# A change to a kernel

A Trainium2 kernel in raw Bass. Each change is traced through the code before it is run; then its result is given, and at the end why.

## The inputs

From the reference program:

~~~python
D_MODEL = 1024
BATCH = 1
SEQ = 256
DEPTH = 2
HEAD_DIM = 64
BRANCH_WIDTH = D_MODEL // 2
MIX_WIDTH = 2 * BRANCH_WIDTH
IN_WIDTH = 4 * MIX_WIDTH
N_HEADS_A = BRANCH_WIDTH // (2 * HEAD_DIM)
N_HEADS_B = BRANCH_WIDTH // HEAD_DIM
N_HEADS_C = BRANCH_WIDTH // HEAD_DIM
N_HEADS_D = BRANCH_WIDTH // HEAD_DIM
DIL_PAIRS = ((128, 1), (512, 4), (2048, 16))
MOBA_BLOCK = 256
MOBA_TOPK = 3
MOBA_CHUNK = 32
Q_BLOCK = 128
N_EVEN = (DEPTH + 1) // 2
N_ODD = DEPTH // 2
EPS = 1e-6
NEG_INF = -1e30
kernel_name = 'hybrid_diff_dilated_moba_stickbreak'
_drawn_inputs = setup_inputs
def setup_inputs(seed: int = 0) -> dict:
    key = jax.random.key(seed)
    ks = jax.random.split(key, 15)
    f32 = jnp.float32
    def nrm(k, shape, sd):
        return jax.random.normal(k, shape, f32) * sd
    return {
        'x': nrm(ks[0], (BATCH, SEQ, D_MODEL), 1.0),
        'c': nrm(ks[1], (BATCH, D_MODEL), 1.0),
        'norm_w': 1.0 + nrm(ks[2], (DEPTH, D_MODEL), 0.02),
        'w_mod': nrm(ks[3], (DEPTH, D_MODEL, 3 * D_MODEL), 0.5 * D_MODEL ** -0.5),
        'b_mod': nrm(ks[4], (DEPTH, 3 * D_MODEL), 0.02),
        'w_in': nrm(ks[5], (DEPTH, D_MODEL, IN_WIDTH), D_MODEL ** -0.5),
        'w_out': nrm(ks[6], (DEPTH, MIX_WIDTH, D_MODEL), MIX_WIDTH ** -0.5),
        'a_q_norm': 1.0 + nrm(ks[7], (N_EVEN, HEAD_DIM), 0.02),
        'a_k_norm': 1.0 + nrm(ks[8], (N_EVEN, HEAD_DIM), 0.02),
        'a_lambda': nrm(ks[9], (N_EVEN, 4, HEAD_DIM), 0.1),
        'a_subln': 1.0 + nrm(ks[10], (N_EVEN, 2 * HEAD_DIM), 0.02),
        'b_q_norm': 1.0 + nrm(ks[11], (N_EVEN, HEAD_DIM), 0.02),
        'b_k_norm': 1.0 + nrm(ks[12], (N_EVEN, HEAD_DIM), 0.02),
        'c_q_norm': 1.0 + nrm(ks[13], (N_ODD, HEAD_DIM), 0.02),
        'c_k_norm': 1.0 + nrm(ks[14], (N_ODD, HEAD_DIM), 0.02),
    }
def setup_inputs(seed=0):
    import zlib
    import numpy as np
    out = dict(_drawn_inputs(seed))
    spreads = {}
    factors = {'norm_w': 8.0,
     'b_mod': 3.503,
     'a_q_norm': 8.0,
     'a_k_norm': 8.0,
     'a_lambda': 8.0,
     'a_subln': 8.0,
     'b_q_norm': 8.0,
     'b_k_norm': 8.0,
     'c_q_norm': 8.0,
     'c_k_norm': 8.0}
    for name, (base, spread) in spreads.items():
        noise = np.random.default_rng([zlib.crc32(name.encode()), seed]).standard_normal(out[name].shape)
        drawn = base * np.exp(spread * noise) if base else spread * noise
        out[name] = __import__('jax').numpy.asarray(drawn.astype(out[name].dtype))
    for name, factor in factors.items():
        out[name] = (out[name] * factor).astype(out[name].dtype)
    return out
~~~

## The kernel

This version passes the check below. Parts that the changes do not touch are left out, as marked.

~~~python
import math
from contextlib import ExitStack
import concourse.bass as bass
from concourse import mybir
F32 = mybir.dt.float32
F32R = mybir.dt.float32r
BF16 = mybir.dt.bfloat16
ALU = mybir.AluOpType
ACT = mybir.ActivationFunctionType
AX = mybir.AxisListType
P = 128
D = 1024
S = 256
LAYERS = 2
KB = D // P
HD = 64
# ... lines 17 to 20 left out
CH = 512
RAW = 10
PIECES = 6
MAPW = 384
K1, Q1, V1, K2, Q2, V2, G1, G2, O0, O1 = range(10)
W_GROUP = (1, 0, 2, 5, 4, 6, 3, 7)
STEPS = 80
# ... lines 28 to 41 left out
FIRST, LAST = [], []
# ... lines 43 to 60 left out
    layer, h = divmod(n, PIECES_OF)
# ... lines 62 to 70 left out
FIRST_SPLITS = [n for n in range(len(FIRST)) if hi_at(n) < 0]
# ... lines 72 to 78 left out
def frees(layer, c, side):
    return FREED[freed_by_scalar(layer, c)].index((layer, c, side)) + 1
def before_in_bank(layer, c, side):
    was = [(la, cc) for la, cc, s in ((la, cc, s) for la in range(LAYERS) for cc in range(10) for s in (side,))
           if RING[la][cc] == RING[layer][c] and (la, cc) < (layer, c)]
    return (*was[-1], side) if was else None
TURN_QK = [{K1: (22, 23), Q1: (24, 25), K2: (36, 37), Q2: (43, 44)}, {K1: (10, 11), Q1: (18, 19)}]
PAIRS = 12
PAIR_AT = [27 + 4 * j for j in range(4)] + [46 + 4 * j for j in range(4)] + [STEPS + 21 + 4 * j for j in range(4)]
# ... lines 88 to 98 stand in the diff
    return [j for j in range(PAIRS) if PAIR_AT[j] + lag == STEPS * layer + g]
def group(j):
    return j // 4
def pv_lag(j):
    return 5 if group(j) == 0 else 6
def sticks_at(layer, g, lag=0):
    m, r = divmod(g - lag - STICK_AT, 2)
    return [m] if layer == 1 and r == 0 and 0 <= m < 8 else []
def turned_at(layer, g):
    out = [("qk", layer, c, s) for c, at in TURN_QK[layer].items() for s in range(2) if at[s] == g]
    out += [("subln", i) for i in range(2) if layer == 0 and SUBLN_AT[i] == g]
# ... lines 110 to 130 stand in the diff
    return sum(mixed_by_scalar(k) == mixed_by_scalar(key) for k in MIXED[:MIXED.index(key) + 1])
R_C, R_NORM, R_BMOD = 0, KB, KB + LAYERS * KB
R_QK = R_BMOD + LAYERS * 3 * KB
R_SUBLN = R_QK + 6
ROWS = R_SUBLN + 1
C_ID, C_TRI, C_NEG = (P * i for i in range(3))
# ... lines 137 to 139 left out
V_A, V_B, V_NW = 0, 2 * KB, 4 * KB
V_QK = 6 * KB
V_SUBLN = V_QK + 6
V_CACT = V_SUBLN + 1
V_TMP = V_CACT + KB
# ... lines 145 to 154 stand in the diff
        def bank(name):
            return ctx.enter_context(nc.psum_tensor(name, [P, 512], F32))
        def sem(name):
            return ctx.enter_context(nc.semaphore(name))
        raw = sb("raw", [P, RAW, 2, CH])
        w_hi = sb("w_hi", [P, PIECES, 2, CH], F32R)
        w_lo = sb("w_lo", [P, PIECES, 2, CH], F32R)
        hy_hi = sb("hy_hi", [P, KB + 4, S], F32R)
        hy_lo = sb("hy_lo", [P, KB + 4, S], F32R)
        xs = sb("xs", [P, 2, D])
# ... lines 165 to 167 left out
        val = sb("val", [P, 2, 2, CH])
        sq = sb("sq", [P, 2, CH])
        qn = sb("qn", [P, 2, CH])
        gt = sb("gt", [P, 2, CH])
        logits = sb("logits", [P, 2, MAPW])
# ... lines 173 to 179 stand in the diff
        exact = sb("exact", [P, 2, P], F32R)
        rows = sb("rows", [P, P])
# ... lines 182 to 188 stand in the diff
        n_ms = sb("n_ms", [P, 2, 16])
        n_y = sb("n_y", [P, 2, 16])
        n_t = sb("n_t", [P, 2, 16])
        x_ms = sb("x_ms", [P, 4])
        x_y = sb("x_y", [P, 2])
        x_t = sb("x_t", [P, 2])
        lam = logits[:, :, :].rearrange("p a b -> p (a b)")[:, 0:4 * HD].rearrange("p (i d) -> p i d", i=4)
        ident, tri, neg = (cst[:, o:o + P] for o in (C_ID, C_TRI, C_NEG))
        dist, causal, dilated = (cst[:, o:o + S] for o in (C_DIST, C_CAUSAL, C_DIL))
# ... lines 198 to 204 stand in the diff
        mixed = bank("mixed")
        sticks = score + [turned]
# ... lines 207 to 225 stand in the diff
        bias_a, bias_ok = sem("bias_a"), sem("bias_ok")
        score_ok, logit_ok, exp_ok, prob_ok = (sem(n) for n in ("score_ok", "logit_ok", "exp_ok", "prob_ok"))
        stick_ok, d_abs, d_exp, d_ln, d_sp, d_hi, sp_ok, d_tri, d_a = (
            sem(n) for n in ("stick_ok", "d_abs", "d_exp", "d_ln", "d_sp", "d_hi", "sp_ok", "d_tri", "d_a"))
        g_abs, g_exp, g_ln, g_sig, g_gate = (sem(n) for n in ("g_abs", "g_exp", "g_ln", "g_sig", "g_gate"))
# ... lines 231 to 241 stand in the diff
            return raw[:, place[key] % RAW, :, :]
        def wait_raw(eng, key):
            eng.wait_ge(raw_full[place[key] % RAW], 16 * (place[key] // RAW + 1))
        def wait_step(eng, at):
            eng.wait_ge(step_ok, at + 1)
        def wait_turned(eng, key):
            eng.wait_ge(turn_ok, TURNED.index(key) + 1)
        def wait_mixed(eng, key):
            eng.wait_ge(mix_ok, MIXED.index(key) + 1)
        block = ctx.enter_context(nc.Block())
        @block.sync
        def _(sp):
            sp.dma_start(rows[:, :], vectors).then_inc(vec_in, 16)
            sp.dma_start(cst[:, C_ID:C_ID + P], consts[:, C_ID:C_ID + P]).then_inc(id_in, 16)
            sp.dma_start(xs[:, :, :], x[0].rearrange("(t p) f -> p t f", p=P)).then_inc(x_in, 16)
            for i, key in enumerate(loads):
# ... lines 258 to 280 stand in the diff
                             xs[:, t, c * CH:(c + 1) * CH]).then_inc(stored, 16)
            sp.wait_ge(stored, 64)
        @block.scalar
        def _(act):
            act.preload_act_table_set("natural_log_exp_and_others")
            def rms_seed(ms, y0, t, ln_sem, seed_sem, seed2_sem, n):
                nc.scalar.activation(y0, ms, ACT.Ln, bias=v[:, V_EPS:V_EPS + 1]).then_inc(ln_sem, 1)
                act.wait_ge(ln_sem, n)
                nc.scalar.activation(y0, y0, ACT.Exp, scale=-0.5).then_inc(seed_sem, 1)
                act.wait_ge(seed_sem, n)
                nc.scalar.activation(t, y0, ACT.Square).then_inc(seed2_sem, 1)
            def split_hi(n):
                wait_raw(act, ("w", n))
                if n >= PIECES:
# ... lines 295 to 328 stand in the diff
            def take_turned(key):
                wait_turned(act, key)
                if key[0] == "qk":
# ... lines 332 to 335 left out
                    nc.scalar.activation(to[:, grp, :, s * P:(s + 1) * P],
                                         turned[:, :].rearrange("p (a s) -> p a s", a=4), ACT.Copy,
                                         scale=v[:, w_col:w_col + 1]).then_inc(turn_act, 1)
                elif key[0] == "subln":
                    i = key[1]
                    nc.scalar.activation(y[:, 2 * i:2 * i + 2, :], turned[:, :].rearrange("p (a s) -> p a s", a=2),
                                         ACT.Copy, scale=v[:, V_SUBLN:V_SUBLN + 1]).then_inc(turn_act, 1)
                elif key[0] == "probs":
                    _, j, o = key
                    if j >= 2:
# ... lines 346 to 353 stand in the diff
                    if group(j) == 0:
                        nc.scalar.activation(y_tok[:, j, :, :], mixed[:, 0:S].rearrange("p (t d) -> p t d", t=2),
                                             ACT.Copy).then_inc(mix_act, 1)
                    else:
                        blk = j if group(j) == 1 else j - 8
                        nc.scalar.activation(y[:, blk, :], mixed[:, 0:S], ACT.Copy).then_inc(mix_act, 1)
                elif key[0] == "stick":
                    wait_mixed(act, key)
                    nc.scalar.activation(y[:, 4 + key[1], :], mixed[:, 0:S], ACT.Copy).then_inc(mix_act, 1)
            def exp_map(j, o):
# ... lines 364 to 369 left out
                for tile, cs in enumerate((slice(0, P), slice(P, MAPW))):
                    i = nc.scalar.activation(probs[:, M % 4, cs], logits[:, M % 2, cs], ACT.Exp, scale=-1.0,
                                             bias=st[:, tile:tile + 1], accum_out=st[:, 2 + tile:3 + tile])
# ... lines 373 to 379 left out
            def take_tile(layer, c, s):
# ... lines 381 to 391 left out
                elif c in (K2, Q2):
                    to, f = (kT, 1.0) if c == K2 else (qT, SCALE)
                    nc.scalar.activation(to[:, 1, 2 * s:2 * s + 2, :], b[:, :].rearrange("p (a s) -> p a s", a=2),
                                         ACT.Copy, scale=f).then_inc(free_act, 1)
                elif c in (G1, G2):
# ... lines 397 to 402 left out
                    nc.scalar.activation(g, g, ACT.Exp, scale=-1.0).then_inc(g_exp, 1)
                    act.wait_ge(g_exp, n + 1)
                    nc.scalar.activation(g, g, ACT.Ln, bias=1.0).then_inc(g_ln, 1)
            for layer in range(LAYERS):
                for g in range(STEPS):
                    at = STEPS * layer + g
# ... lines 409 to 425 stand in the diff
                            act.wait_ge(x_rms, 2 + t)
                            nc.scalar.activation(xn[:, t, :], xs[:, t, :], ACT.Copy, scale=x_t[:, t:t + 1]).then_inc(xn_ok, 1)
                        if at == X_AT[t] + 1:
                            for half in range(2):
                                h_hi(5 + 2 * t + half, slice(4 * half, 4 * half + 4), slice(t * P, t * P + P))
# ... lines 431 to 436 left out
                    for m in sticks_at(layer, g, 5):
                        act.wait_ge(d_tri, m + 1)
                        if m >= 4:
                            wait_mixed(act, ("stick", (m - 4) // 2))
# ... lines 441 to 490 left out
        def _(dve):
            steps = [0]
            def link(ins):
                steps[0] += 1
                ins.then_inc(dve_step, 1)
                dve.wait_ge(dve_step, steps[0])
            def col(i, n=1):
                return v[:, i:i + n]
            def split_lo(n):
                dve.wait_ge(hi_done, n + 1)
                nc.vector.tensor_tensor(w_lo[:, n % PIECES, :, :], raw_tile(("w", n)),
                                        w_hi[:, n % PIECES, :, :], ALU.subtract).then_inc(lo_done, 1)
# ... lines 503 to 528 stand in the diff
                                        ALU.subtract).then_inc(h_ok, 1)
            nc.vector.memset(col(V_EPS), EPS)
            nc.vector.memset(col(V_ONE), 1.0)
            dve.wait_ge(cols_T, 1)
            nc.vector.tensor_copy(cols[:, :], turned[:, 0:ROWS]).then_inc(cols_ok, 1)
            dve.wait_ge(act_c, 1)
# ... lines 535 to 556 stand in the diff
                                                   scale=1.0, scalar=0.0, op0=ALU.mult, op1=ALU.add,
                                                   accum_out=col(V_LAM + i))
                if i == 0:
                    link(j)
            j.then_inc(vec_c, 1)
            def logits_of(j, o):
# ... lines 563 to 567 left out
                else:
                    dve.wait_ge(cst_in, 16)
# ... lines 570 to 573 left out
                for tile, (cs, bs) in enumerate(((slice(0, P), slice(P, S)), (slice(P, MAPW), slice(0, S)))):
                    i = nc.vector.tensor_tensor_reduce(
                        out=logits[:, M % 2, cs], in0=score[o][:, cs], in1=of[:, bs],
                        scale=f, scalar=3e38, op0=ALU.add, op1=ALU.min, accum_out=st[:, tile:tile + 1])
# ... lines 578 to 612 left out
            def norm_tiles(n):
# ... lines 614 to 618 left out
                for s in range(2):
                    if n:
                        was = NORMS[n - 1] if n != 5 else NORMS[3]
# ... lines 622 to 626 left out
            def gate_tile(layer, c, s, lag):
# ... lines 628 to 635 left out
                if lag == 4:
# ... lines 637 to 644 left out
                    dve.wait_ge(free_dve, frees(layer, c, s))
                    nc.vector.tensor_tensor(ys, ys, g.rearrange("p (a s) -> p a s", a=2), ALU.mult).then_inc(y_ok, 1)
                if lag == 6:
                    dve.wait_ge(y_hi_ok, n + 1)
                    nc.vector.tensor_tensor(hy_lo[:, to:to + 2, :], ys, hy_hi[:, to:to + 2, :],
                                            ALU.subtract).then_inc(y_lo_ok, 1)
            def update_x(layer, c, s):
                half, wide = c - O0, slice(CH * (c - O0), CH * (c - O0) + CH)
                wait_step(dve, done_at(layer, c, s))
                nc.vector.tensor_tensor(sq[:, half, :], bank_of(layer, c, s)[:, :], gate[:, wide],
                                        ALU.mult).then_inc(free_dve, 1)
                dve.wait_ge(free_dve, frees(layer, c, s))
                nc.vector.tensor_tensor(xs[:, s, wide], xs[:, s, wide], sq[:, half, :],
                                        ALU.add).then_inc(upd if layer == 0 else out_ok, 1)
# ... lines 659 to 670 stand in the diff
                    for t in range(2):
                        if at == X_AT[t] + 1:
                            wait_turned(dve, ("x", t))
                            wait_mixed(dve, ("x", t))
                            for half, b, freed in ((0, turned, turn_dve), (1, mixed, mix_dve)):
# ... lines 676 to 679 left out
                                i.then_inc(freed, 1)
                                dve.wait_ge(freed, (turned_free if half == 0 else mixed_free)(("x", t)))
                                nc.vector.tensor_copy(col(V_TMP), col(V_EPS)).then_inc(h_pre, 1)
# ... lines 683 to 714 left out
                    for m in sticks_at(layer, g, 2):
# ... lines 716 to 720 left out
                        nc.vector.scalar_tensor_tensor(
                            out=probs[:, m % 4, :], in0=sticks[m % 3][:, 0:MAPW], scalar=0.0,
                            in1=logits[:, m % 2, :], op0=ALU.max, op1=ALU.add).then_inc(d_sp, 1)
# ... lines 724 to 726 left out
                                if done_at(layer, c, s) + lag == at:
                                    gate_tile(layer, c, s, lag)
                    if at == 44:
# ... lines 730 to 754 stand in the diff
                    pool.wait_ge(logit_ok, M - 3)
                b = bias[:, M % 4, :]
                nc.gpsimd.tensor_scalar(b, dist, slope(M // 2, M % 2), 0.0, ALU.mult, ALU.add).then_inc(bias_a, 1)
                pool.wait_ge(bias_a, M - 7)
                nc.gpsimd.tensor_tensor(b, b, dilated, ALU.add).then_inc(bias_ok, 1)
        @block.tensor
        def _(pe):
            def mm(o, a, b, start, stop):
                return nc.tensor.matmul(o, a, b, start=start, stop=stop, skip_group_check=True)
# ... lines 764 to 767 left out
            def turned_left(key):
                i = TURNED.index(key)
                if i:
                    was = TURNED[i - 1]
                    pe.wait_ge(turn_act if turned_by_scalar(was) else turn_dve, turned_free(was))
            def mixed_left(key):
                i = MIXED.index(key)
                if i:
                    was = MIXED[i - 1]
                    pe.wait_ge(mix_act if mixed_by_scalar(was) else mix_dve, mixed_free(was))
# ... lines 778 to 809 left out
            def two_heads(grp, blk, slots):
                pair = [(mixed[HD * o:HD * o + HD, :], slice(HD * (2 * blk + o), HD * (2 * blk + o + 1)), probsT[:, slots[o], :])
# ... lines 812 to 817 left out
            def mix_pair(j):
# ... lines 819 to 822 left out
                elif j == 8:
                    pe.wait_ge(free_act, frees(1, V1, 1))
                pe.wait_ge(turn_act, turned_free(("probs", j, 1)))
                mixed_left(("pair", j))
                if group(j) == 0:
# ... lines 828 to 830 left out
                    mm(mixed[:, P:S], pT[:, S:MAPW], val[:, 0, 1, f], False, True).then_inc(mix_ok, 1)
                else:
                    two_heads(int(group(j) == 1), j % 4, [(2 * j + o) % 4 for o in range(2)])
            def mix_sticks(i):
                pe.wait_ge(d_a, 2 * i + 2)
                if i == 0:
# ... lines 837 to 862 stand in the diff
                    pe.wait_ge(turn_act, turned_free(("qk", 0, Q1, 1)))
                elif j == 4:
                    pe.wait_ge(turn_act, turned_free(("qk", 0, Q2, 1)))
                elif j == 8:
                    pe.wait_ge(turn_act, turned_free(("qk", 1, Q1, 1)))
                    pe.wait_ge(free_dve, frees(0, O1, 1))
# ... lines 869 to 871 left out
                pair = [(qT[HD * o:HD * o + HD, grp, j % 4, :], kT[HD * o:HD * o + HD, grp, j % 4, :]) for o in range(2)]
                for o, (q, k) in enumerate(pair):
                    mm(score[o][:, 0:P], q[:, 0:P], k[:, 0:P], True, True)
                for o, (q, k) in enumerate(pair):
                    mm(score[o][:, P:MAPW], q[:, P:S], k[:, 0:S], True, True).then_inc(score_ok, 1)
            def stick_logits(m):
# ... lines 878 to 885 left out
                half = slice(HD * (m % 2), HD * (m % 2) + HD)
# ... lines 887 to 900 left out
            def project(layer, g):
# ... lines 902 to 913 left out
                if p == 0:
                    was = before_in_bank(layer, c, s)
                    if was:
                        freed = free_act if freed_by_scalar(was[0], was[1]) else free_dve
# ... lines 918 to 927 left out
                for a in range(2 if by_columns(layer, c) else 1):
                    for kk in range(2):
# ... lines 930 to 932 left out
                        if by_columns(layer, c):
                            f = slice(2 * P * s + P * a, 2 * P * s + P * a + P)
                            i = mm3(b[:, a * S:(a + 1) * S], wh[:, kk, f], wl[:, kk, f],
                                    hy_hi[:, hb, :], hy_lo[:, hb, :], start, stop)
                        else:
                            ts = slice(s * P, s * P + P)
                            i = mm3(b[:, :], hy_hi[:, hb, ts], hy_lo[:, hb, ts], wh[:, kk, :], wl[:, kk, :], start, stop)
                i.then_inc(step_ok, 1)
# ... lines 941 to 958 stand in the diff
                    for j in pairs_at(layer, g):
                        scores(j)
                    for m in sticks_at(layer, g):
                        stick_logits(m)
                    for key in turned_at(layer, g):
                        if key[0] == "qk":
                            turn_norm(*key[1:])
                        elif key[0] == "subln":
# ... lines 967 to 972 stand in the diff
                        stick_sums(m)
                    for key in mixed_at(layer, g):
                        if key[0] == "pair":
# ... lines 976 to 985 stand in the diff
    import numpy as np
    p, col = np.arange(P)[:, None], np.arange(S)[None, :]
    d = P + p - col
    count = sum(((d % dil == 0) & (d <= window)).astype(int) for window, dil in ((128, 1), (512, 4), (2048, 16)))
# ... lines 990 to 995 left out
    return np.concatenate([np.asarray(a, np.float32) for a in parts], axis=1)
def small_vectors(inputs):
# ... lines 998 to 1001 left out
    used = np.concatenate(rows, axis=0)
    return np.concatenate([used, np.zeros((P - len(used), P), used.dtype)], axis=0)
def tiles_of(a):
    import numpy as np
# ... lines 1006 to 1018 stand in the diff
    for layer in range(LAYERS):
        for c in range(10):
            w, col = (w_in[layer], CH * W_GROUP[c]) if c < O0 else (w_out[layer], CH * (c - O0))
            chunks[layer, c] = tiles_of(w[:, col:col + CH])
    return np.stack([chunks[layer, c][p] for layer, c, p in ORDER])
def kernel(**inputs):
    import numpy as np
    import concourse.bacc as bacc
    from concourse.bass_utils import run_bass_kernel_spmd
    nc = bacc.Bacc("TRN2", target_bir_lowering=False, num_devices=1)
# ... lines 1029 to 1035 stand in the diff
            for name, a in arrays.items()]
    out = nc.dram_tensor("out_x", (1, S, D), F32, kind="ExternalOutput").ap()
    program(nc, *args, out)
    return run_bass_kernel_spmd(nc, [arrays], core_ids=[0]).results[0]["out_x"]
~~~

## The check

Each version is built for the chip and then run in the instruction-level simulator with its race detector on. The run must end, and the outputs must be finite and agree with the reference within bounds. A version can fail by a data race, a semaphore race, a deadlock, NaN or inf, wrong values, a read of memory that it has not written, or a refusal by the build. The simulator fills memory that was never written with NaN and refuses most reads of bytes that still belong to an earlier tile.

## Change 1, to the kernel above

~~~diff
--- before.py
+++ after.py
@@ -88,11 +88,14 @@
 SUBLN_AT = (51, 52)
 STICK_AT = 42
 X_AT = (78, STEPS + 1)
-MODS = 12
-MOD_AT = (-1, 3, 8, 14, 28, 45, 48, 65, 68, 71, STEPS + 24, STEPS + 35)
-MOD_SUM = (-1, 4, 9, 15, 30, 47, 50, 67, 70, 73, STEPS + 26, STEPS + 37)
-GATES = (4, 5, 10, 11)
-H_AT = (5, 10, 16)
+FIRST_AT = (-1, -1, 5, 11)
+SHIFT, SCALED, GATE = range(3)
+FIRST_MODS = [[(0, kind, k) for k in (2 * p, 2 * p + 1) for kind in (SCALED, SHIFT)] for p in range(4)]
+LATER_MODS = ([(0, GATE, k) for k in range(KB)] + [(1, kind, k) for kind in (SCALED, SHIFT) for k in range(KB)]
+              + [(1, GATE, k) for k in range(KB)])
+MOD_AT = [25 + 2 * i for i in range(24)] + [STEPS + 24 + 4 * i for i in range(8)]
+GATE_ROWS = (42, STEPS + 56)
+H_AT = (0, 6, 12)
 NORMS = [(0, K1), (0, Q1), (0, K2), (0, Q2), (0, "subln"), (1, K1), (1, Q1)]
 PARTS = [2, 4, 6, 8, 9, 11, 13]
 def pairs_at(layer, g, lag=0):
@@ -110,21 +113,22 @@
     out += [("probs", j, 1) for j in pairs_at(layer, g, 3) if group(j) == 0]
     out += [("probs", j, o) for o in range(2) for j in pairs_at(layer, g, 3 + o) if group(j)]
     out += [("x", t) for t in range(2) if X_AT[t] == STEPS * layer + g]
+    out += [("first", p) for p in (0, 2) if FIRST_AT[p] == STEPS * layer + g]
     return out
 def mixed_at(layer, g):
     at = STEPS * layer + g
     out = [("pair", j) for j in range(PAIRS) if PAIR_AT[j] + pv_lag(j) == at]
     out += [("stick", m // 2) for m in sticks_at(layer, g, 6) if m % 2]
-    out += [("mod", i) for i in range(MODS) if MOD_AT[i] == at]
-    out += [("sum", i) for i in range(MODS) if MOD_SUM[i] == at]
+    out += [("gate", layer, c) for c in range(2) if GATE_ROWS[layer] + c == at]
+    out += [("first", p) for p in (1, 3) if FIRST_AT[p] == at]
     out += [("x", t) for t in range(2) if X_AT[t] == at]
     return out
-TURNED = [key for layer in range(LAYERS) for g in range(STEPS) for key in turned_at(layer, g)]
+TURNED = [key for layer in range(LAYERS) for g in range(-1 if layer == 0 else 0, STEPS) for key in turned_at(layer, g)]
 MIXED = [key for layer in range(LAYERS) for g in range(-1 if layer == 0 else 0, STEPS) for key in mixed_at(layer, g)]
 def turned_by_scalar(key):
     return key[0] != "x"
 def mixed_by_scalar(key):
-    return key[0] in ("pair", "stick", "mod")
+    return key[0] in ("pair", "stick", "gate", "first")
 def turned_free(key):
     return sum(turned_by_scalar(k) == turned_by_scalar(key) for k in TURNED[:TURNED.index(key) + 1])
 def mixed_free(key):
@@ -145,10 +149,11 @@
 V_LAM = V_TMP + 8
 V_EPS = V_LAM + 8
 V_ONE = V_EPS + 1
-V_N = V_ONE + 1
+V_MOD = V_ONE + 1
+V_N = V_MOD + LAYERS * 3 * KB
 def slope(j, o):
     return 2.0 ** (-2 * (j + 1)) if group(j) == 0 else 2.0 ** (-(2 * (j % 4) + o + 1))
-def program(nc, x, w_mod, w, b_mod, a_lambda, vectors, consts, out):
+def program(nc, x, w_mod, w, a_lambda, vectors, consts, out):
     with ExitStack() as ctx:
         def sb(name, shape, dt=F32):
             return ctx.enter_context(nc.sbuf_tensor(name, shape, dt))
@@ -173,7 +178,7 @@
         probs = sb("probs", [P, 4, MAPW])
         probsT = sb("probsT", [P, 4, MAPW])
         bias = sb("bias", [P, 4, S])
-        acc = sb("acc", [P, 2, CH])
+        c_rows = sb("c_rows", [P, D])
         gate = sb("gate", [P, D])
         sp_hi = sb("sp_hi", [P, 2, MAPW], F32R)
         sp_lo = sb("sp_lo", [P, 2, MAPW], F32R)
@@ -182,7 +187,6 @@
         cols = sb("cols", [P, ROWS])
         v = sb("v", [P, V_N])
         cst = sb("cst", [P, CONSTS])
-        c32 = sb("c32", [P, KB, 32])
         mask_id = sb("mask_id", [P, P], BF16)
         mask_tri = sb("mask_tri", [P, P], BF16)
         stat = sb("stat", [P, 4, 8])
@@ -198,7 +202,7 @@
         tri_r, neg_r = exact[:, 0, :], exact[:, 1, :]
         y_tok = gt[:, :, :].rearrange("p a b -> p (a b)").rearrange("p (h t d) -> p h t d", h=4, t=2)
         xn = kT[:, :, :, :].rearrange("p a b c -> p (a b c)").rearrange("p (t f) -> p t f", t=2)
-        junk = [a[:, :, :].rearrange("p a b -> p (a b)") for a in (qn, acc)]
+        junk = [a[:, :, :].rearrange("p a b -> p (a b)") for a in (qn, gt)]
         proj = [bank(f"proj{i}") for i in range(4)]
         score = [bank("score0"), bank("score1")]
         turned = bank("turned")
@@ -207,19 +211,19 @@
         def bank_of(layer, c, side):
             return (proj + score)[2 * RING[layer][c] + side]
         raw_full = [sem(f"raw_full{i}") for i in range(RAW)]
-        x_in, vec_in, lam_in, cst_in, gate_in = (sem(n) for n in ("x_in", "vec_in", "lam_in", "cst_in", "gate_in"))
+        x_in, vec_in, lam_in, cst_in = (sem(n) for n in ("x_in", "vec_in", "lam_in", "cst_in"))
         id_in = sem("id_in")
-        cols_T, cols_ok, zeroed = sem("cols_T"), sem("cols_ok"), sem("zeroed")
+        cols_T, cols_ok = sem("cols_T"), sem("cols_ok")
         act_c, vec_c = sem("act_c"), sem("vec_c")
         exact_ok, masks_ok = sem("exact_ok"), sem("masks_ok")
         hi_done, lo_done, step_ok = sem("hi_done"), sem("lo_done"), sem("step_ok")
         free_act, free_dve = sem("free_act"), sem("free_dve")
         turn_ok, turn_act, turn_dve = sem("turn_ok"), sem("turn_act"), sem("turn_dve")
         mix_ok, mix_act, mix_dve = sem("mix_ok"), sem("mix_act"), sem("mix_dve")
-        mod_used, mod_ok = sem("mod_used"), sem("mod_ok")
+        mod_done, ab_ok, gate_col = sem("mod_done"), sem("ab_ok"), sem("gate_col")
+        c_T, c_ok = sem("c_T"), sem("c_ok")
         x_sq, x_ln, x_seed, x_seed2, x_sum, x_rms, xn_ok = (
             sem(n) for n in ("x_sq", "x_ln", "x_seed", "x_seed2", "x_sum", "x_rms", "xn_ok"))
-        xT_T, xT_ok = sem("xT_T"), sem("xT_ok")
         h_pre, h_hi_ok, h_ok = sem("h_pre"), sem("h_hi_ok"), sem("h_ok")
         sq_ok, ms_ok, n_ln, n_seed, n_seed2, rn_ok, qn_ok = (
             sem(n) for n in ("sq_ok", "ms_ok", "n_ln", "n_seed", "n_seed2", "rn_ok", "qn_ok"))
@@ -231,11 +235,12 @@
         y_ok, y_hi_ok, y_lo_ok = sem("y_ok"), sem("y_hi_ok"), sem("y_lo_ok")
         upd, out_ok, stored = sem("upd"), sem("out_ok"), sem("stored")
         dve_step = sem("dve_step")
+        mods = [m for group_ in FIRST_MODS for m in group_] + LATER_MODS
         loads = []
-        for i in range(4):
-            loads += [("mod", i, q) for q in range(4)] + [("w", n) for n in range(3 * i, 3 * i + 3)]
+        for p in range(4):
+            loads += [("mod", m) for m in FIRST_MODS[p]] + [("w", n) for n in range(3 * p, 3 * p + 3)]
         later = [(hi_at(n), 1, ("w", n)) for n in range(12, len(FIRST))]
-        later += [(MOD_AT[i] - 2, 0, ("mod", i, q)) for i in range(4, MODS) for q in range(4)]
+        later += [(at - 1, 0, ("mod", m)) for at, m in zip(MOD_AT, LATER_MODS)]
         loads += [key for _, _, key in sorted(later)]
         place = {key: i for i, key in enumerate(loads)}
         def raw_tile(key):
@@ -258,23 +263,16 @@
                 if i >= RAW:
                     was = loads[i - RAW]
                     if was[0] == "mod":
-                        if was[2] == 3:
-                            wait_mixed(sp, ("mod", was[1]))
-                        else:
-                            sp.wait_ge(mod_used, 3 * was[1] + was[2] + 1)
+                        sp.wait_ge(mod_done, mods.index(was[1]) + 1)
                     else:
                         sp.wait_ge(lo_done, was[1] + 1)
-                whence = w_mod[key[1], key[2]] if key[0] == "mod" else w[key[1]]
+                whence = w_mod[mods.index(key[1])] if key[0] == "mod" else w[key[1]]
                 sp.dma_start(raw_tile(key), whence.rearrange("p (k n) -> p k n", k=2)).then_inc(raw_full[i % RAW], 16)
                 if key == ("w", 2):
                     sp.dma_start(lam, a_lambda.rearrange("a i d -> a (i d)").broadcast_to([P, 4 * HD])
                                  .rearrange("p (i d) -> p i d", i=4)).then_inc(lam_in, 16)
                 if key == ("w", 11):
                     sp.dma_start(cst[:, C_TRI:], consts[:, C_TRI:]).then_inc(cst_in, 16)
-                    sp.dma_start(gate[:, :], b_mod[0:1, 2 * D:3 * D].broadcast_to([P, D])).then_inc(gate_in, 16)
-                if i == place["w", 43] + RAW:
-                    sp.wait_ge(free_dve, frees(0, O1, 1))
-                    sp.dma_start(gate[:, :], b_mod[1:2, 2 * D:3 * D].broadcast_to([P, D])).then_inc(gate_in, 16)
             for i, (t, c) in enumerate((t, c) for t in range(2) for c in range(2)):
                 sp.wait_ge(out_ok, i + 1)
                 sp.dma_start(out[0, t * P:(t + 1) * P, c * CH:(c + 1) * CH],
@@ -295,34 +293,37 @@
                     wait_step(act, LAST[n - PIECES])
                 nc.scalar.activation(w_hi[:, n % PIECES, :, :], raw_tile(("w", n)), ACT.Copy).then_inc(hi_done, 1)
             def h_hi(n, blocks, ts):
-                act.wait_ge(h_pre, n)
+                act.wait_ge(h_pre, n - 4)
                 nc.scalar.activation(hy_hi[:, blocks, ts], y[:, blocks, ts], ACT.Copy).then_inc(h_hi_ok, 1)
             def square_x(tile, t, cs, junk):
                 nc.scalar.activation(junk, xs[:, t, cs], ACT.Square, scale=D ** -0.5,
                                      accum_out=x_ms[:, tile:tile + 1]).then_inc(x_sq, 1)
-            def take_mod(i):
-                wait_mixed(act, ("mod", i))
-                if i >= 2:
-                    act.wait_ge(mix_ok, MIXED.index(("sum", i - 2)) + 1)
-                nc.scalar.activation(acc[:, i % 2, :], mixed[:, :], ACT.Copy).then_inc(mix_act, 1)
+            def first_blocks(p):
+                key, b = ("first", p), (turned, mixed)[p % 2]
+                freed = (turn_act, mix_act)[p % 2]
+                (wait_turned, wait_mixed)[p % 2](act, key)
+                act.wait_ge(ab_ok, p + 1)
+                for i in range(2):
+                    k = 2 * p + i
+                    j = nc.scalar.activation(y[:, k, :], b[:, i * S:(i + 1) * S], ACT.Identity,
+                                             scale=v[:, V_A + k:V_A + k + 1], bias=v[:, V_B + k:V_B + k + 1])
+                j.then_inc(freed, 1)
+                act.wait_ge(freed, (turned_free, mixed_free)[p % 2](key))
+                nc.scalar.activation(hy_hi[:, 2 * p:2 * p + 2, :], y[:, 2 * p:2 * p + 2, :], ACT.Copy).then_inc(h_hi_ok, 1)
             act.wait_ge(cols_ok, 1)
             nc.scalar.activation(v[:, V_CACT:V_CACT + KB], cols[:, R_C:R_C + KB], ACT.Exp, scale=-1.0).then_inc(act_c, 1)
             act.wait_ge(x_in, 16)
-            for t in range(2):
-                square_x(t, t, slice(0, D), junk[t])
-            act.wait_ge(x_sq, 2)
+            square_x(0, 0, slice(0, D), junk[0])
+            for half in range(2):
+                act.wait_ge(c_T, half + 1)
+                nc.scalar.activation(c_rows[:, half * CH:(half + 1) * CH], proj[half][:, :], ACT.Copy).then_inc(c_ok, 1)
+            act.wait_ge(x_sq, 1)
+            act.wait_ge(x_sum, 1)
             rms_seed(x_ms[:, 0:2], x_y[:, 0:2], x_t[:, 0:2], x_ln, x_seed, x_seed2, 1)
             act.wait_ge(x_rms, 1)
-            for t in range(2):
-                nc.scalar.activation(xn[:, t, :], xs[:, t, :], ACT.Copy, scale=x_t[:, t:t + 1]).then_inc(xn_ok, 1)
-            for i in range(4):
-                act.wait_ge(xT_T, i + 1)
-                nc.scalar.activation(y[:, 2 * i:2 * i + 2, :], proj[i][:, :].rearrange("p (a s) -> p a s", a=2),
-                                     ACT.Copy).then_inc(xT_ok, 1)
-            take_mod(0)
-            split_hi(0)
-            h_hi(1, slice(0, 2), slice(0, S))
-            for n in FIRST_SPLITS[1:]:
+            nc.scalar.activation(xn[:, 0, :], xs[:, 0, :], ACT.Copy, scale=x_t[:, 0:1]).then_inc(xn_ok, 1)
+            first_blocks(0)
+            for n in FIRST_SPLITS:
                 split_hi(n)
             act.wait_ge(vec_c, 2)
             nc.scalar.activation(v[:, V_LAM + 2:V_LAM + 4], v[:, V_LAM:V_LAM + 2], ACT.Exp).then_inc(act_c, 1)
@@ -346,8 +347,10 @@
                         wait_mixed(act, ("pair", j - 2))
                     nc.scalar.activation(probsT[:, (2 * j + o) % 4, :], turned[:, 0:MAPW], ACT.Copy).then_inc(turn_act, 1)
             def take_mixed(key):
-                if key[0] == "mod":
-                    take_mod(key[1])
+                if key[0] == "gate":
+                    c = key[2]
+                    wait_mixed(act, key)
+                    nc.scalar.activation(gate[:, c * CH:(c + 1) * CH], mixed[:, :], ACT.Copy).then_inc(mix_act, 1)
                 elif key[0] == "pair":
                     j = key[1]
                     wait_mixed(act, key)
@@ -409,17 +412,16 @@
                     for key in mixed_at(layer, g - 1) if at else []:
                         take_mixed(key)
                     if at in H_AT:
-                        p = H_AT.index(at) + 1
-                        h_hi(p + 1, slice(2 * p, 2 * p + 2), slice(0, S))
+                        first_blocks(H_AT.index(at) + 1)
                     if at in (74, 76, 78, 80):
                         k = (at - 74) // 2
                         act.wait_ge(upd, k + 1)
                         if k >= 2:
-                            act.wait_ge(x_sq, k + 1)
+                            act.wait_ge(x_sq, k)
                         square_x(k, k // 2, slice(CH * (k % 2), CH * (k % 2) + CH), qn[:, k % 2, :])
                     for t in range(2):
                         if at == (77, 81)[t]:
-                            act.wait_ge(x_sum, t + 1)
+                            act.wait_ge(x_sum, t + 2)
                             rms_seed(x_ms[:, 2 * t:2 * t + 1], x_y[:, t:t + 1], x_t[:, t:t + 1],
                                      x_ln, x_seed, x_seed2, 2 + t)
                         if at == X_AT[t]:
@@ -503,26 +505,34 @@
             def refine(ms, y0, t, link_last=True):
                 link(nc.vector.scalar_tensor_tensor(out=t, in0=ms, scalar=EPS, in1=t, op0=ALU.add, op1=ALU.mult))
                 return nc.vector.scalar_tensor_tensor(out=t, in0=t, scalar=-3.0, in1=y0, op0=ALU.add, op1=ALU.mult)
-            def take_sum(i):
-                wait_mixed(dve, ("sum", i))
-                if i in GATES:
-                    dve.wait_ge(gate_in, 16 if i < 6 else 32)
-                    g = gate[:, CH * (i % 2):CH * (i % 2) + CH]
-                    nc.vector.tensor_tensor(g, g, mixed[:, :], ALU.subtract).then_inc(mix_dve, 1)
-                    return
-                layer, p = divmod(i, 6)
-                b = R_BMOD + 3 * KB * layer + 2 * p
-                o = KB * layer + 2 * p
-                nc.vector.tensor_tensor(col(V_B + o, 2), mixed[:, 0:2], cols[:, b:b + 2], ALU.add)
-                nc.vector.tensor_tensor(col(V_TMP, 2), mixed[:, 2:4], cols[:, b + KB:b + KB + 2], ALU.add).then_inc(mix_dve, 1)
-                dve.wait_ge(mix_dve, mixed_free(("sum", i)))
-                link(nc.vector.scalar_tensor_tensor(out=col(V_A + o, 2), in0=col(V_TMP, 2), scalar=1.0,
-                                                    in1=col(V_NW + o, 2), op0=ALU.add, op1=ALU.mult))
-            def make_h(p):
-                dve.wait_ge(xT_ok, p + 1)
-                for k in range(2 * p, 2 * p + 2):
-                    i = nc.vector.tensor_scalar(y[:, k, :], y[:, k, :], col(V_A + k), col(V_B + k), ALU.mult, ALU.add)
-                i.then_inc(h_pre, 1)
+            def take_mod(m):
+                layer, kind, k = m
+                i = mods.index(m)
+                wait_raw(dve, ("mod", m))
+                if i == 0:
+                    dve.wait_ge(c_ok, 2)
+                tile = raw_tile(("mod", m)).rearrange("p a b -> p (a b)")
+                nc.vector.tensor_tensor_reduce(out=tile, in0=tile, in1=c_rows[:, :], scale=1.0, scalar=0.0,
+                                               op0=ALU.mult, op1=ALU.add,
+                                               accum_out=col(V_MOD + KB * (3 * layer + kind) + k)).then_inc(mod_done, 1)
+            def take_scale(layer, k, n):
+                b, o, m = R_BMOD + 3 * KB * layer + k, KB * layer + k, V_MOD + 3 * KB * layer + k
+                dve.wait_ge(mod_done, 2 * (k + 2) if layer == 0 else 16 + 24)
+                nc.vector.tensor_tensor(col(V_B + o, n), col(m, n), cols[:, b:b + n], ALU.add)
+                link(nc.vector.tensor_tensor(col(V_TMP, n), col(m + KB, n), cols[:, b + KB:b + KB + n], ALU.add))
+                nc.vector.scalar_tensor_tensor(out=col(V_A + o, n), in0=col(V_TMP, n), scalar=1.0,
+                                               in1=col(V_NW + o, n), op0=ALU.add, op1=ALU.mult).then_inc(ab_ok, 1)
+            def take_gate(layer):
+                b, m = R_BMOD + 3 * KB * layer + 2 * KB, V_MOD + 3 * KB * layer + 2 * KB
+                dve.wait_ge(mod_done, 16 + (8 if layer == 0 else 32))
+                nc.vector.tensor_tensor(col(m, KB), col(m, KB), cols[:, b:b + KB], ALU.add).then_inc(gate_col, 1)
+            def first_blocks(p):
+                for m in FIRST_MODS[p]:
+                    take_mod(m)
+                take_scale(0, 2 * p, 2)
+                h_lo(p + 1, slice(2 * p, 2 * p + 2), slice(0, S))
+                for n in range(3 * p, 3 * p + 3):
+                    split_lo(n)
             def h_lo(n, blocks, ts):
                 dve.wait_ge(h_hi_ok, n)
                 nc.vector.tensor_tensor(hy_lo[:, blocks, ts], y[:, blocks, ts], hy_hi[:, blocks, ts],
@@ -535,22 +545,20 @@
             dve.wait_ge(cols_ok, 1)
             link(nc.vector.tensor_scalar_add(col(V_CACT, KB), col(V_CACT, KB), 1.0))
             link(nc.vector.reciprocal(col(V_CACT, KB), col(V_CACT, KB)))
-            dve.wait_ge(zeroed, 1)
-            nc.vector.tensor_tensor(c32[:, :, 0:1], col(V_CACT, KB).unsqueeze(2),
-                                    cols[:, R_C:R_C + KB].unsqueeze(2), ALU.mult).then_inc(vec_c, 1)
+            nc.vector.tensor_tensor(col(V_CACT, KB), col(V_CACT, KB), cols[:, R_C:R_C + KB], ALU.mult).then_inc(vec_c, 1)
             nc.vector.tensor_scalar_mul(col(V_NW, 2 * KB), cols[:, R_NORM:R_NORM + 2 * KB], -0.5)
             for i in range(6):
                 f = 0.5 * SCALE if i % 2 == 0 else -0.5
                 nc.vector.tensor_scalar_mul(col(V_QK + i), cols[:, R_QK + i:R_QK + i + 1], f)
             link(nc.vector.tensor_scalar_mul(col(V_SUBLN), cols[:, R_SUBLN:R_SUBLN + 1], -0.5 * (1.0 - LAMBDA_INIT)))
+            dve.wait_ge(x_in, 16)
+            nc.vector.tensor_tensor_reduce(out=junk[1], in0=xs[:, 1, :], in1=xs[:, 1, :], scale=1.0 / D, scalar=0.0,
+                                           op0=ALU.mult, op1=ALU.add, accum_out=x_ms[:, 1:2]).then_inc(x_sum, 1)
             dve.wait_ge(x_seed2, 1)
             refine(x_ms[:, 0:2], x_y[:, 0:2], x_t[:, 0:2]).then_inc(x_rms, 1)
-            take_sum(0)
-            make_h(0)
-            split_lo(0)
-            h_lo(1, slice(0, 2), slice(0, S))
-            for n in FIRST_SPLITS[1:]:
-                split_lo(n)
+            dve.wait_ge(x_rms, 1)
+            nc.vector.tensor_scalar_mul(xn[:, 1, :], xs[:, 1, :], x_t[:, 1:2]).then_inc(xn_ok, 1)
+            first_blocks(0)
             dve.wait_ge(lam_in, 16)
             for i in range(2):
                 j = nc.vector.tensor_tensor_reduce(out=y_tok[:, 0, 0, 0:HD], in0=lam[:, 2 * i, :], in1=lam[:, 2 * i + 1, :],
@@ -659,12 +667,8 @@
             for layer in range(LAYERS):
                 for g in range(STEPS + layer):
                     at = STEPS * layer + g
-                    if at:
-                        for key in mixed_at(layer, g - 1):
-                            if key[0] == "sum":
-                                take_sum(key[1])
                     if at in H_AT:
-                        make_h(H_AT.index(at) + 1)
+                        first_blocks(H_AT.index(at) + 1)
                     for c, s in tiles_done(layer, g) if g else [(O1, 1)] if layer else []:
                         if c >= O0:
                             update_x(layer if g else 0, c, s)
@@ -730,25 +734,29 @@
                         nc.vector.tensor_scalar_mul(mask_id[:, :], ident, MASKED)
                         nc.vector.tensor_copy(mask_tri[:, :], tri).then_inc(masks_ok, 1)
                     for n in pieces_lo(layer, g):
-                        split_lo(n)
-                    if at in H_AT:
-                        p = H_AT.index(at) + 1
-                        h_lo(p + 1, slice(2 * p, 2 * p + 2), slice(0, S))
+                        if n >= 12:
+                            split_lo(n)
+                    for i, m in enumerate(LATER_MODS):
+                        if MOD_AT[i] == at:
+                            take_mod(m)
+                            if m == (0, GATE, KB - 1) or m == (1, GATE, KB - 1):
+                                take_gate(m[0])
+                            if m == (1, SHIFT, KB - 1):
+                                take_scale(1, 0, KB)
                     for t in range(2):
                         if at == (76, 80)[t]:
-                            dve.wait_ge(x_sq, 2 * t + 4)
+                            dve.wait_ge(x_sq, 2 * t + 3)
                             nc.vector.tensor_tensor(x_ms[:, 2 * t:2 * t + 1], x_ms[:, 2 * t:2 * t + 1],
                                                     x_ms[:, 2 * t + 1:2 * t + 2], ALU.add).then_inc(x_sum, 1)
                         if at == (77, 81)[t]:
                             dve.wait_ge(x_seed2, 2 + t)
-                            dve.wait_ge(x_sum, 1 + t)
+                            dve.wait_ge(x_sum, 2 + t)
                             refine(x_ms[:, 2 * t:2 * t + 1], x_y[:, t:t + 1], x_t[:, t:t + 1]).then_inc(x_rms, 1)
                         if at == X_AT[t] + 1:
                             for half in range(2):
                                 h_lo(5 + 2 * t + half, slice(4 * half, 4 * half + 4), slice(t * P, t * P + P))
         @block.gpsimd
         def _(pool):
-            nc.gpsimd.memset(c32[:, :, :], 0.0).then_inc(zeroed, 1)
             pool.wait_ge(cst_in, 16)
             for M in range(8, 16):
                 if M >= 12:
@@ -837,26 +845,23 @@
                     pe.wait_ge(free_act, frees(1, V2, 1))
                 mixed_left(("stick", i))
                 two_heads(1, i, [(2 * i + o) % 4 for o in range(2)])
-            def mod_rows(i):
-                if ("mod", i) != MIXED[0]:
-                    mixed_left(("mod", i))
-                for q in range(4):
-                    wait_raw(pe, ("mod", i, q))
-                    for kk in range(2):
-                        k = 2 * q + kk
-                        j = mm(mixed[32 * (k % 4):32 * (k % 4) + 32, :], c32[:, k, :], raw_tile(("mod", i, q))[:, kk, :],
-                               k < 4, k >= 4)
-                    j.then_inc(mod_used if q < 3 else mix_ok, 1)
-            def mod_sum(i):
-                mixed_left(("sum", i))
-                pe.wait_ge(mix_act, mixed_free(("mod", i)))
-                if i in GATES:
-                    pe.wait_ge(cst_in, 16)
-                    mm(mixed[:, :], neg, acc[:, i % 2, :], True, True).then_inc(mix_ok, 1)
-                else:
-                    for f in range(4):
-                        j = mm(mixed[:, f:f + 1], acc[:, i % 2, f * P:(f + 1) * P], v[:, V_ONE:V_ONE + 1], f == 0, True)
-                    j.then_inc(mix_ok, 1)
+            def gate_rows(layer, c):
+                key = ("gate", layer, c)
+                pe.wait_ge(gate_col, layer + 1)
+                mixed_left(key)
+                for i in range(4):
+                    m = V_MOD + 3 * KB * layer + 2 * KB + 4 * c + i
+                    j = mm(mixed[:, i * P:(i + 1) * P], v[:, m:m + 1].broadcast_to([P, P]), ident, i == 0, True)
+                j.then_inc(mix_ok, 1)
+            def first_turn(p):
+                key, b = ("first", p), (turned, mixed)[p % 2]
+                if FIRST_AT[p] >= 0:
+                    (turned_left, mixed_left)[p % 2](key)
+                for a in range(2):
+                    for t in range(2):
+                        s = nc.tensor.transpose(b[:, a * S + t * P:a * S + (t + 1) * P],
+                                                xn[:, t, (2 * p + a) * P:(2 * p + a + 1) * P], ident)
+                s.then_inc((turn_ok, mix_ok)[p % 2], 1)
             def scores(j):
                 if j == 0:
                     pe.wait_ge(free_act, frees(0, V1, 1))
@@ -941,18 +946,17 @@
             pe.wait_ge(id_in, 16)
             pe.wait_ge(vec_in, 16)
             nc.tensor.transpose(turned[:, 0:P], rows[:, :], ident).then_inc(cols_T, 1)
-            for i in range(4):
-                if i == 0:
-                    pe.wait_ge(xn_ok, 2)
-                for a in range(2):
-                    for t in range(2):
-                        s = nc.tensor.transpose(proj[i][:, a * S + t * P:a * S + (t + 1) * P],
-                                                xn[:, t, (2 * i + a) * P:(2 * i + a + 1) * P], ident)
-                s.then_inc(xT_T, 1)
             pe.wait_ge(vec_c, 1)
-            mod_rows(0)
-            mod_sum(0)
-            pe.wait_ge(xT_ok, 4)
+            for half in range(2):
+                for i in range(4):
+                    m = V_CACT + 4 * half + i
+                    s = mm(proj[half][:, i * P:(i + 1) * P], v[:, m:m + 1].broadcast_to([P, P]), ident, i == 0, True)
+                s.then_inc(c_T, 1)
+            pe.wait_ge(cols_ok, 1)
+            pe.wait_ge(xn_ok, 2)
+            first_turn(0)
+            first_turn(1)
+            pe.wait_ge(c_ok, 2)
             for layer in range(LAYERS):
                 for g in range(STEPS):
                     project(layer, g)
@@ -967,6 +971,8 @@
                             turn_subln(key[1])
                         elif key[0] == "probs":
                             turn_probs(*key[1:])
+                        elif key[0] == "first":
+                            first_turn(key[1])
                         else:
                             turn_x(key[1])
                     for m in sticks_at(layer, g, 4):
@@ -976,10 +982,10 @@
                             mix_pair(key[1])
                         elif key[0] == "stick":
                             mix_sticks(key[1])
-                        elif key[0] == "mod":
-                            mod_rows(key[1])
-                        elif key[0] == "sum":
-                            mod_sum(key[1])
+                        elif key[0] == "gate":
+                            gate_rows(*key[1:])
+                        elif key[0] == "first":
+                            first_turn(key[1])
                         else:
                             mix_x(key[1])
 def constants():
@@ -1006,13 +1012,9 @@
     return np.ascontiguousarray(a.reshape(4, 2, P, CH).transpose(0, 2, 1, 3)).reshape(4, P, 2 * CH)
 def mod_tiles(w_mod):
     import numpy as np
-    out = []
-    for layer in range(LAYERS):
-        for p in range(4):
-            o = 2 * P * p
-            out.append(np.concatenate([w_mod[layer][:, o:o + 2 * P], w_mod[layer][:, D + o:D + o + 2 * P]], axis=1))
-        out += [w_mod[layer][:, 2 * D + CH * i:2 * D + CH * (i + 1)] for i in range(2)]
-    return np.stack([tiles_of(a) for a in out])
+    order = [m for group_ in FIRST_MODS for m in group_] + LATER_MODS
+    return np.stack([np.ascontiguousarray(w_mod[layer][:, D * kind + P * k:D * kind + P * (k + 1)].T)
+                     for layer, kind, k in order])
 def weight_tiles(w_in, w_out):
     import numpy as np
     chunks = {}
@@ -1029,7 +1031,6 @@
     given = {name: np.asarray(a) for name, a in inputs.items()}
     arrays = {"in_x": np.ascontiguousarray(given["x"]), "in_w_mod": mod_tiles(given["w_mod"]),
               "in_w": weight_tiles(given["w_in"], given["w_out"]),
-              "in_b_mod": np.ascontiguousarray(given["b_mod"]),
               "in_a_lambda": np.ascontiguousarray(given["a_lambda"]),
               "in_vectors": small_vectors(given), "in_constants": constants()}
     args = [nc.dram_tensor(name, a.shape, mybir.dt.from_np(a.dtype), kind="ExternalInput").ap()
~~~

### Trace

1. The diff, in order.
 - Schedule constants: 12 mods become 16 `FIRST_MODS` plus 32 `LATER_MODS`. `H_AT` becomes (0, 6, 12), with `FIRST_AT` and `GATE_ROWS` new.
 - `TURNED`/`MIXED`: keys "first" and "gate" are new, "mod"/"sum" go, and TURNED starts at g=-1.
 - Memory: `V_MOD` adds 48 columns, `c_rows` replaces `acc`, `c32` goes, `junk[1]` becomes `gt`.
 - Semaphores: `mod_done`, `ab_ok`, `gate_col`, `c_T`, `c_ok` are new. `gate_in`, `zeroed`, `mod_used`, `xT_*` go.
 - Sync: mod tiles wait on `mod_done`; the gate DMAs go.
 - Scalar: `first_blocks`, `c_rows` copies, gate copies, new x_sq/x_sum/h_pre thresholds.
 - Vector: `take_mod`, `take_scale`, `take_gate`, `first_blocks`, a square sum of x tile 1.
 - Pool: memset gone. PE: `gate_rows`, `first_turn`, c broadcast into proj[0..1].
 - Host: mod tiles transposed, b_mod argument gone.

2. Space: `acc` was 2*512*4 = 4096 B and `c_rows` is 1024*4 = 4096 B. `c32` frees 1024 B and `v` grows 192 B, so the total shrinks.

3. Is the c broadcast right? `mm(proj[half][:, i*P..], v[:, m:m+1].broadcast_to([P, P]), ident, i == 0, True)`. With lhsT.T @ rhs, each output row is the column v[:, m] laid along n. Column k of `cols` holds c[128k+p], so c_rows[:, 512*half+128*i+n] is the activated c in order. The first matmul clears the bank's written bits; the other three land on clear bits and overwrite, as the Trainium skill's PSUM page states. The stationary operand has free step 0, with partitions still from dim 0. PE waits `vec_c` 1, incremented by the in-place product.

4. Mod arithmetic. Host tile = w_mod[:, D*kind+P*k ...].T, [128, 1024]; `take_mod` multiplies by c_rows and sums into column V_MOD+8*(3*layer+kind)+k. Shift is kind 0 and scale kind 1, matching the removed code's columns o and D+o. `take_scale` reads m and m+KB, with biases b and b+KB. A = (1+scale)*(-0.5 norm); `refine` gives -2*rsqrt, so the signs cancel. The gate was bias minus neg times acc; it is now bias plus sum. Values agree.

5. `mod_done` counts: p=0 gives 4 and `2*(k+2)` with k=0 is 4; p=1 k=2 is 8; p=3 k=6 is 16. Gate 0 waits 24 (16+8), scale of layer 1 waits 40, gate 1 waits 48. `mods.index` follows DVE order, so each sync wait names the right tile. (1,SHIFT,7) is later index 23, at 25+46=71, before x blocks at 79.

6. Start order, for a cycle. Scalar: exp, square of x tile 0, then waits c_T. PE's c_T waits vec_c; DVE gives it after act_c 1, which is already issued. DVE then makes x_sum 1; Scalar seeds; DVE refines and scales xn tile 1; Scalar scales tile 0; xn_ok reaches 2 only with both. PE waits `cols_ok` before overwriting `turned`. Then first_turn(0), (1). DVE's first mod waits c_ok 2, posted before the seeds. No cycle.

7. Raw ring of 10: mods 0-3, w0-2 at 4-6, mods 7-10, w3-5 at 11-13. Load 10 needs mod 0, loads 11-13 need mods 1-3, load 14 needs lo_done 1. All come from DVE's first_blocks(0). Loads 18-20 (w6-8) need mods at 8-10, used at at=0. Loads 25-27 need mods 15-17, used at 6. Load 28 needs w6's lo, also at 6. Later one mod and about one w per two steps keep a ten-load lead.

8. Could DVE and Scalar lock at 6? Scalar's `first_blocks(2)` waits ab_ok 3, and DVE must first finish split_lo(3..5), needing hi_done 6. The body of `hi_at` is left out. With six `PIECES`, pieces below 6 need no step to free their slot, and `FIRST_SPLITS` takes those with hi_at negative. Nothing printed places piece 5 at or after 6. Pieces 6-8 wait for the last steps of 0-2, which need only block 0. At 12, `take_scale` precedes split_lo(11), so Scalar gets ab_ok 4 before its split 11 is needed.

9. `first` keys. first_turn(2) at 5 waits turn_act 1, from Scalar's first_blocks(0). first_turn(3) at 11 waits mix_act 1. Inside first_blocks, freed counts are 1, 1, 2, 2. Does Scalar's later walk take a "first" key twice? `take_mixed` has no branch for it, so nothing is issued. `take_turned` does only a satisfied wait.

10. xn aliases kT; PE still reads xn at 11. The first kT turn is at 22, behind `turn_ok` from later PE transposes, so reads are finished.

11. Other counters. x_sq is now 1, then 2..5: DVE waits 3 and 5; Scalar's reuse of qn waits 2 and 3. x_sum is 1, 2, 3, matching `t + 2`. h_pre is now incremented only by x blocks, 1..4, matching n-4. h_hi_ok and h_ok still total 4 before n=5. mix_dve holds only x keys: 1, 2.

12. Gate: Scalar now writes what DVE's `update_x` reads without a direct wait. Is that a race? Layer 0's copies are issued at 43 and 44; updates come near 74. In between DVE waits `y_hi_ok` for output activations, which Scalar issues after them. The skill calls ScalarE strict FIFO, so that wait covers the gate. For the layer 1 overwrite, PE waits gate_col 2, which DVE posts at 132 after the update at 80; Scalar waits for that matmul.

13. V_A and V_B: Scalar reads after ab_ok, behind the linked TMP op. Layer 1's are read by DVE at 79, after update_x's own free_dve waits, later than at 71. `junk[1]` in `gt` is written before x_sum; DVE's lambda scratch in the same bytes follows x_seed2, which needed x_sum. c_rows is read from proj before PE projects, by `c_ok` 2.

14. Operands: ACT.Identity takes [P,1] scale and bias; the skill says identity appears in every set. The program signature and the array order match after b_mod is dropped.

15. The riskiest access is DVE's read of the Scalar-written `gate`, closed by `dve.wait_ge(y_hi_ok, n + 1)`. Remaining doubt is in the omitted `hi_at` and the zero-step stationary operand. No fault follows from the printed lines; a pass is expected.

Verdict before the run: it passes the check (chance of passing: 77 in 100).

### Result

The version passed the check. It also gave the right result on a Trainium2 chip.

## Why change 1 passed

A near version deadlocked:

~~~text
DeadlockException: Deadlock detected!
simulate(): machine quiescent with 12 timeline(s) still parked — deadlock:
  Core 0: DVE waits for ACT, ACT waits for DVE.
  Core 0: DVE is stuck at I-1717 (TensorTensor, kernel.py:538): h_hi_ok (Sem145) is 4 and must be >= 5. ACT I-759 (Activation, kernel.py:297) would add 1, but ACT is stuck at it; 3 more instructions would add to it.
  Core 0: ACT is stuck at I-759 (Activation, kernel.py:297): h_pre (Sem144) is 2 and must be >= 5. DVE I-1738 (TensorCopy, kernel.py:686) would add 1, but comes 13 instructions after I-1717, where DVE is stuck; 1 more instruction would add to it. What has yet to be added would bring it only to 4.
[cut]
~~~

From that version to this one:

~~~diff
--- before.py
+++ after.py
@@ -294,5 +294,5 @@
                 nc.scalar.activation(w_hi[:, n % PIECES, :, :], raw_tile(("w", n)), ACT.Copy).then_inc(hi_done, 1)
             def h_hi(n, blocks, ts):
-                act.wait_ge(h_pre, n)
+                act.wait_ge(h_pre, n - 4)
                 nc.scalar.activation(hy_hi[:, blocks, ts], y[:, blocks, ts], ACT.Copy).then_inc(h_hi_ok, 1)
             def square_x(tile, t, cs, junk):
~~~

The easiest place to break is the renumbering of `h_pre`. The change removes `make_h`, whose four trips each did `.then_inc(h_pre, 1)`. The first four pairs of blocks now come from Scalar's `first_blocks`, which writes `y` and `hy_hi` itself and adds to `turn_act` or `mix_act` and to `h_hi_ok`, but not to `h_pre`. The remaining `h_pre` increments are the x blocks' `tensor_copy(col(V_TMP), col(V_EPS))`: two halves for each of two `t`, 4 in all. Yet `h_hi` is still called with n = 5 to 8, because `h_hi_ok` carries 4 from the first blocks. So `act.wait_ge(h_pre, n - 4)` asks for 1 to 4, while `h_lo` still asks `h_hi_ok` for n.

The near version asked for n. Its message shows the result: ACT I-759 needs `h_pre` >= 5 at value 2, and "What has yet to be added would bring it only to 4". DVE I-1717 waits for `h_hi_ok` 5 at value 4, which only the stuck ACT adds. The deciding rule is the code's count: a threshold above all the increments cannot be met.

The other new counts also close: `mod_done` at 4, 8, 12, 16, 24, 40 and 48, `x_sq` 1 to 5, `x_sum` 1 to 3. The wait `act.wait_ge(ab_ok, p + 1)` follows each `take_scale` of layer 0.

The trace in hindsight. Step 11 decided it: `h_pre` is incremented only by the x blocks, 1 to 4, "matching n-4", and `h_hi_ok` totals 4 before n=5. Both recount correctly and are exactly what the near run confirms. 

Some steps rested on left-out lines: the `hi_at` and `LAST` timing in steps 7 and 8, the Scalar call of `take_turned` in step 9, the tile completion times in step 12. Step 10 names only the turns at 22 and not the `kT` write for `K2` in `take_tile`, whose time is not printed.

The result settles the doubts about `hi_at` and the zero-step stationary operand: the simulator run and the chip run both gave the right result.

To carry over. When a change moves some producers off a semaphore, list the increments that remain and recompute every wait that used the old running index, here `h_pre` apart from `h_hi_ok`.
